# A change to a kernel

A Trainium2 kernel in Tile. Each change is traced through the code before it is run; then its result is given, and at the end why.

## The inputs

From the reference program:

~~~python
D_MODEL = 1024
BATCH = 1
SEQ = 1024
DEPTH = 1
CHUNK = 64
Q_BLOCK = 128
SB_HEADS = 8
SB_HEAD_DIM = 64
SB_WIDTH = SB_HEADS * SB_HEAD_DIM
HG_HEADS = 4
HG_HEAD_DIM = 128
HG_WIDTH = HG_HEADS * HG_HEAD_DIM
N_BRANCH = 2
D_FF = 4 * D_MODEL
IN_COLS = 3 * SB_WIDTH + 4 * HG_WIDTH + N_BRANCH * D_MODEL
EPS = 1e-6
kernel_name = "hybrid_stickbreak_hgrn2_gated_merge"
_drawn_inputs = setup_inputs
def setup_inputs(seed: int = 0) -> dict:
    key = jax.random.key(seed)
    ks = jax.random.split(key, 14)
    f32 = jnp.float32
    def nrm(k, shape, fan_in):
        return jax.random.normal(k, shape, f32) * (fan_in ** -0.5)
    return {
        "x": jax.random.normal(ks[0], (BATCH, SEQ, D_MODEL), f32),
        "norm1_g": 1.0 + 0.05 * jax.random.normal(ks[1], (DEPTH, D_MODEL), f32),
        "w_in": nrm(ks[2], (DEPTH, D_MODEL, IN_COLS), D_MODEL),
        "b_gate": 0.05 * jax.random.normal(ks[3], (DEPTH, N_BRANCH * D_MODEL), f32),
        "lb_logits": 0.5 * jax.random.normal(ks[4], (DEPTH + 1, HG_WIDTH), f32),
        "hg_norm_g": 1.0 + 0.05 * jax.random.normal(ks[5], (DEPTH, HG_WIDTH), f32),
        "w_o_sb": nrm(ks[6], (DEPTH, SB_WIDTH, D_MODEL), SB_WIDTH),
        "w_o_hg": nrm(ks[7], (DEPTH, HG_WIDTH, D_MODEL), HG_WIDTH),
        "w_out": nrm(ks[8], (DEPTH, D_MODEL, D_MODEL), D_MODEL),
        "norm2_g": 1.0 + 0.05 * jax.random.normal(ks[9], (DEPTH, D_MODEL), f32),
        "w_ff1": nrm(ks[10], (DEPTH, D_MODEL, D_FF), D_MODEL),
        "w_ff2": nrm(ks[11], (DEPTH, D_FF, D_MODEL), D_FF),
        "final_g": 1.0 + 0.05 * jax.random.normal(ks[12], (D_MODEL,), f32),
    }
def setup_inputs(seed=0):
    import zlib
    import numpy as np
    out = dict(_drawn_inputs(seed))
    spreads = {}
    factors = {'b_gate': 6.422, 'lb_logits': 2.921, 'hg_norm_g': 3.533}
    for name, (base, spread) in spreads.items():
        noise = np.random.default_rng([zlib.crc32(name.encode()), seed]).standard_normal(out[name].shape)
        drawn = base * np.exp(spread * noise) if base else spread * noise
        out[name] = __import__('jax').numpy.asarray(drawn.astype(out[name].dtype))
    for name, factor in factors.items():
        out[name] = (out[name] * factor).astype(out[name].dtype)
    return out
~~~

## The kernel

This version passes the check below. Parts that the changes do not touch are left out, as marked.

~~~python
from collections import deque
from contextlib import ExitStack
import concourse.bass as bass
import concourse.tile as tile
from concourse import mybir
from concourse._compat import with_exitstack
from concourse.masks import make_identity
F32 = mybir.dt.float32
F32R = mybir.dt.float32r
I32 = mybir.dt.int32
U8 = mybir.dt.uint8
AF = mybir.ActivationFunctionType
# ... lines 13 to 16 left out
P = 128
T = 1024
D = 1024
NT = T // P
KT = D // P
# ... lines 22 to 25 left out
NHG = 4
# ... lines 27 to 30 left out
C_F, C_I, C_QH, C_GH = 1536, 2048, 2560, 3072
C_GA, C_GB = 3584, 4608
# ... lines 33 to 50 left out
):
    nc = tc.nc
    X = x[0]
    OUT = out[0]
    W_IN, W_OSB, W_OHG, W_OUT = w_in[0], w_o_sb[0], w_o_hg[0], w_out[0]
    W_F1, W_F2 = w_ff1[0], w_ff2[0]
    N_FULL, N_HALF = 40, 10
    AHEAD = 2
    cpool = ctx.enter_context(tc.tile_pool(name="consts", bufs=1))
    small = ctx.enter_context(tc.tile_pool(name="small", bufs=2))
    spool = ctx.enter_context(tc.tile_pool(name="slots", bufs=N_FULL))
    hpool = ctx.enter_context(tc.tile_pool(name="halves", bufs=N_HALF))
    wpool = ctx.enter_context(tc.tile_pool(name="wts", bufs=2))
    psum = ctx.enter_context(tc.tile_pool(name="psum", bufs=8, space=PSUM))
    def slot(name, dt=F32):
        return spool.tile([P, 1024], dt, tag="s", name=name)
    def slot_n(name, n, dt=F32):
        if n <= 512:
            return hpool.tile([P, 512], dt, tag="h", name=name)
        return slot(name, dt)
    def bank(name):
        return psum.tile([P, 512], F32, tag="p", name=name)
    class Lane:
        def __init__(self):
            self.ends = []
            self.last = None
            self.gates = ()
# ... lines 78 to 83 left out
    def open_block(name):
        cur[0] = name
        lane = lanes[name]
        lane.gates = (lane.last,)
        if name == "main":
            lane.ends.append(lane.last)
        else:
            ends = lanes["main"].ends
            lane.gates += tuple(ends[-AHEAD : len(ends) - AHEAD + 1])
# ... lines 93 to 103 left out
    def load(dst, src):
        last_load[0] = after(nc.sync.dma_start(dst, src), last_load[0])
# ... lines 106 to 110 left out
    def hi_lo(h, l, src):
        hi_copy(h, src)
        return lo_sub(l, src, h)
    def mul(out, a, b):
        nc.vector.tensor_tensor(out=out, in0=a, in1=b, op=ALU.mult)
    def halves():
        return ((i, slice(i * 512, (i + 1) * 512)) for i in range(2))
# ... lines 118 to 125 left out
    for tb in range(2):
        load_x(tb)
    NPR = 44
    prow = slot_n("prow", P)[0:NPR, 0:P]
    r0 = 0
    for src, n in (
        (norm1_g[0], 8),
        (norm2_g[0], 8),
        (b_gate[0], 16),
        (lb_logits[0], 4),
        (lb_logits[1], 4),
# ... lines 137 to 140 left out
    for tb in (2, 3):
# ... lines 142 to 144 left out
    prm = cpool.tile([P, NPR], F32, tag="prm", name="prm")
    nc.vector.tensor_copy(prm, pt[:, :NPR])
    G1, G2, BG, LB0, LB1, HGN = 0, 8, 16, 32, 36, 40
# ... lines 148 to 183 left out
    class Acts:
        def __init__(self, name):
            self.name = name
            self.t = {}
        def make(self, half, kp):
            self.t[half, kp] = (
                slot(f"{self.name}h{half}{kp}", F32R),
                slot(f"{self.name}l{half}{kp}", F32R),
            )
            return self.t[half, kp]
        def mov(self, kt, half):
            h, l = self.t[half, kt // 2]
            c = (kt % 2) * 512
            return h[:, c : c + 512], l[:, c : c + 512]
# ... lines 198 to 201 left out
    def norm_transpose(acts, half, src, gain0, name, lane):
        for kp in range(KT // 2):
            hi, lo = acts.make(half, kp)
# ... lines 205 to 224 left out
    class Quads:
        def __init__(self):
            self.raw, self.hl, self.s1 = {}, {}, []
# ... lines 228 to 230 left out
        def fill(self, pr, src, name):
# ... lines 232 to 258 left out
        def split(self, i, kp, src, pr=0, n=4):
            if (i, kp) not in self.hl:
                self.hl[i, kp] = tuple(slot(f"sq{n_}{i}{kp}", F32R) for n_ in "hl")
            h, l = (self.part(t, pr, n) for t in self.hl[i, kp])
            self.last_lo = hi_lo(h, l, self.part(src, pr, n))
        def sums(self, pr, n, first=True, then=True):
# ... lines 265 to 275 left out
            for kp in range(2):
                if pr == 0 and first:
                    self.s1.append(slot(f"sq1{kp}"))
                if first:
                    tt(self.s1[kp], r[1, kp], r[1, kp + 2], ALU.add)
                    tt(r[1, kp], r[0, kp], r[1, kp], ALU.subtract)
                    tt(r[0, kp], self.s1[kp], r[0, kp], ALU.subtract)
            for kp in range(2):
                if then:
                    tt(r[0, kp + 2], r[0, kp + 2], r[0, kp], ALU.subtract)
        def sum_form(self, i):
            r = self.raw
            src = {
                6: (r[0, 0], r[0, 1]),
                5: self.s1,
# ... lines 291 to 294 left out
            for kp in range(2):
                self.split(i, kp, src[kp])
        def form(self, i, k, c0=0, n=512):
            h, l = self.hl[i, k // 2]
            c = (k % 2) * 512 + c0
            return h[:, c : c + n], l[:, c : c + n]
    class Unit:
        def __init__(self, name, pieces, wide=False):
            self.name = name
            self.pieces = pieces
            self.wide = wide
            self.raw = None
            self.hl = None
        def load(self):
            if self.raw is not None:
                return
            self.raw = []
            for i, dmas in enumerate(self.pieces):
                r = wpool.tile([P, 1024], F32, tag="raw", name=f"{self.name}r{i}")
                for lo_c, n, src in dmas:
                    kt = src.shape[1]
                    dst = r.rearrange("p (k c) -> p k c", k=kt)
                    load(dst[:, :, lo_c : lo_c + n], src)
                self.raw.append(r)
        def split(self):
            if self.hl is not None:
                return
            self.load()
            self.hl = []
            for i, r in enumerate(self.raw):
                if self.wide:
                    h = slot(f"{self.name}h{i}", F32R)
                    l = slot(f"{self.name}l{i}", F32R)
                else:
                    h = wpool.tile([P, 1024], F32R, tag="whi", name=f"{self.name}h{i}")
                    l = wpool.tile([P, 1024], F32R, tag="wlo", name=f"{self.name}l{i}")
                hi_lo(h, l, r)
                self.hl.append((h, l))
    def cols_unit(name, parts):
        dmas, c = [], 0
        for mat, c0, n in parts:
            dmas.append((c, n, mat[:, c0 : c0 + n].rearrange("(k p) c -> p k c", p=P)))
# ... lines 337 to 343 stand in the diff
        def add(self, units, body):
            self.jobs.append((units, body))
            return len(self.jobs)
        def _start(self):
# ... lines 348 to 354 stand in the diff
            nxt = []
            for us, _ in self.jobs[self.pos + 1 :]:
                nxt += [u for u in us if u.hl is None]
                if len(nxt) >= 2:
                    break
            if nxt:
                nxt[0].split()
            if len(nxt) > 1:
                nxt[1].load()
        def step(self):
            if self.gen is None:
                if self.pos >= len(self.jobs):
                    return False
                self._start()
            open_block("fill")
            if next(self.gen, StopIteration) is StopIteration:
                self.gen = None
                self.pos += 1
            return True
        def advance(self, n, upto):
            for _ in range(n):
                if self.pos >= upto or not self.step():
                    return
        def finish(self, upto):
            while self.pos < upto:
                if not self.step():
                    return
    st = Stream()
    def three(ps, wh, wl, xh, xl, first, last, goes_on=False):
        matmul(ps, wh, xh, start=first, stop=False, skip_group_check=goes_on)
        matmul(ps, wh, xl, start=False, stop=False, skip_group_check=goes_on)
        matmul(ps, wl, xh, start=False, stop=last, skip_group_check=goes_on)
    def proj_half(ps, hl, mov, nk, half, wcol=lambda k: k * P):
        wh, wl = hl
        for kt in range(nk):
            c = wcol(kt)
            xh, xl = mov(kt, half)
            three(ps, wh[:, c : c + P], wl[:, c : c + P], xh, xl, kt == 0, kt == nk - 1)
            if kt % 2 == 1:
                yield
    def proj_jobs(group, acts):
        def body():
            for half in range(2):
                for name, unit, ep in group:
                    ps = bank(f"{name}_{half}")
                    yield from proj_half(ps, unit.hl[0], acts.mov, KT, half)
                    ep(ps, half)
        return st.add([u for _, u, _ in group], body)
    def token_steps(name, unit, acts, tbs, epilogue):
        for tb in tbs:
            ps = bank(f"{name}_{tb}")[:, 0:256]
            for kt in range(KT):
                sh, sl = acts.stat(kt, tb)
                wh, wl = unit.hl[kt // 4]
                cs = slice((kt % 4) * 256, (kt % 4 + 1) * 256)
                three(ps, sh, sl, wh[:, cs], wl[:, cs], kt == 0, kt == KT - 1)
                if kt == 3:
                    yield
            epilogue(ps, tb)
            yield
    def wide_unit(name, mat, c0):
        return Unit(
# ... lines 417 to 431 left out
    xn = Acts("xn")
# ... lines 433 to 437 left out
    vt, qk, osb = {}, {}, {}
    def v_epilogue(quad):
        def ep(ps, tb):
            if tb % 2 == 0:
                vt[quad, tb // 2] = slot(f"V{quad}_{tb // 2}", F32R)
            V = vt[quad, tb // 2].rearrange("p (t h s d) -> p t h s d", t=2, h=4, s=2)
            src = ps.rearrange("p (h d) -> p h d", h=4)
            hi_lo(V[:, tb % 2, :, 0, :], V[:, tb % 2, :, 1, :], src)
# ... lines 446 to 449 left out
    def qk_epilogue(h):
        def ep(ps, half):
            if half == 0:
                qk[h] = tuple(slot(f"{n}{h}", F32R) for n in ("QH", "QL", "KS"))
            QH, QL, KS = qk[h]
            cs = slice(half * 512, (half + 1) * 512)
            hi_copy(KS[0:64, cs], ps[64:128])
            hi_copy(QH[0:64, cs], ps[0:64])
            lo_sub(KS[64:128, cs], ps[64:128], KS[0:64, cs])
            lo_sub(QL[0:64, cs], ps[0:64], QH[0:64, cs])
            for Q in (QH, QL):
                nc.gpsimd.dma_start(Q[64:128, cs].bitcast(F32), Q[0:64, cs].bitcast(F32))
# ... lines 462 to 464 left out
    def v_job(quad):
        unit = v_unit(quad)
# ... lines 467 to 472 left out
    def first_job():
        name, u_qk, ep = qk_item(0)
        u_v = v_unit(0)
        def body():
            v_ep = v_epilogue(0)
            for half in range(2):
                ps = bank(f"{name}_{half}")
                yield from proj_half(ps, u_qk.hl[0], xn.mov, KT, half)
                ep(ps, half)
                if half == 0:
                    u_v.split()
                    yield
                    st.prefetch()
                yield from token_steps("pjv0", u_v, xn, range(4 * half, 4 * half + 4), v_ep)
# ... lines 487 to 496 left out
    def scores(h, qb):
# ... lines 498 to 501 left out
        for s0 in range(0, nk, 512):
# ... lines 503 to 513 left out
            c0, e = int(s0 == 0), m - (s0 + m == nk)
# ... lines 515 to 536 left out
    def turn(h, qb):
# ... lines 538 to 551 left out
        tiles = wTt[h, qc]
# ... lines 553 to 556 left out
        for i, (th, tl) in enumerate(tiles):
# ... lines 558 to 561 left out
            for kb in range(n):
                s0 = (4 * i + kb) * P
# ... lines 564 to 571 left out
        tiles = wTt.pop((h, qc))
# ... lines 573 to 595 left out
    hg, ohg = {}, {}
# ... lines 597 to 600 left out
    def f_epilogue(h):
        def ep(ps, half):
# ... lines 603 to 617 left out
    def i_job(h):
        unit = wide_unit(f"wi{h}", W_IN, C_I + h * P)
        def ep(ps, tb):
            for j in range(2):
                if tb == 0:
                    hg[h + j, "v"] = slot(f"v{h + j}")
                nc.scalar.copy(hg[h + j, "v"][:, tb * P : (tb + 1) * P], ps[:, j * P : (j + 1) * P])
        return st.add([unit], lambda: token_steps(f"pji{h}", unit, xn, range(NT), ep))
    def silu_epilogue(h, key):
        def ep(ps, half):
            t = hg_slot(h, key, half)
            nc.scalar.activation(t, ps, AF.Sigmoid)
            mul(t, ps, t)
        return ep
    j_hg = {}
    for h in range(NHG):
        for key, c0, ep in (
            ("f", C_F, f_epilogue(h)),
            ("q", C_QH, silu_epilogue(h, "q")),
            ("g", C_GH, silu_epilogue(h, "g")),
        ):
# ... lines 639 to 663 left out
    def hg_levels(h):
        dec, k, q = (hg[h, n] for n in ("pp", "k", "q"))
        sc = hg[h, "sc"] = slot(f"sc{h}")
        def scores_of(name):
            open_block("main")
            banks = []
            for half in range(2):
                S = bank(f"{name}_{half}")
                for c in range(4):
                    cs = slice((4 * half + c) * P, (4 * half + c + 1) * P)
                    matmul(S[:, c * P : (c + 1) * P], k[:, cs], q[:, cs], start=True, stop=True)
                banks.append(S)
            return banks
        banks = scores_of(f"sd{h}")
        for half, cs in halves():
            mul(q[:, cs], q[:, cs], dec[:, cs])
        for half, cs in halves():
            mul(chunks(sc[:, cs]), chunks(banks[half]), over_chunks(ident))
        yield
        for l in range(7):
            H = 1 << l
            n = 512 // (2 * H)
            if l < 6:
                banks = scores_of(f"sl{h}_{l}")
            else:
                open_block("main")
                S = bank(f"sl{h}_{l}")
# ... lines 691 to 698 left out
            for half, cs in halves():
# ... lines 700 to 704 left out
                mul(kv[:, :, 0, :], kv[:, :, 0, :], right.to_broadcast([P, n, H]))
                mul(qv[:, :, 1, :], qv[:, :, 1, :], left.to_broadcast([P, n, H]))
                mul(right, right, left)
            if l < 6:
                for half, cs in halves():
# ... lines 710 to 712 left out
            else:
                nc.scalar.copy(
                    chunks(sc)[0:H, :, H:P], S[0:H].rearrange("p (c t) -> p c t", t=H)
                )
            yield
    def hg_tail(h):
        dec, k, q, g, v, sc = (hg.pop((h, n)) for n in ("pp", "k", "q", "g", "v", "sc"))
        fc = small.tile([P, NT], F32, tag="fc", name=f"fc{h}")
        nc.vector.tensor_copy(fc, chunks(dec)[:, :, P - 1])
        kh, qh, ktk, Ss = k, q, dec, k
        open_block("main")
        for half in range(2):
            n = 4 - half
            pk = bank(f"pk{h}_{half}")
            for c in range(n):
                cs = slice((4 * half + c) * P, (4 * half + c + 1) * P)
                transpose(pk[:, c * P : (c + 1) * P], kh[:, cs])
            nc.scalar.copy(ktk[:, half * 512 : half * 512 + n * P], pk[:, : n * P])
        yield
        open_block("main")
        for half in range(2):
            pkv = bank(f"pkv{h}_{half}")
            for j in range(4 - half):
# ... lines 736 to 741 stand in the diff
                else:
                    nc.vector.scalar_tensor_tensor(
                        out=dst,
                        in0=Ss[:, cs],
                        scalar=fc[:, c : c + 1],
                        in1=pkv[:, js],
                        op0=ALU.mult,
                        op1=ALU.add,
                    )
        yield
        ons = []
        for half in range(2):
            open_block("main")
            po = bank(f"pho{h}_{half}")
            ssq = small.tile([P, 4], F32, tag="ssq4", name=f"hss{h}_{half}")
            sq = small.tile([P, P], F32, tag="sq", name=f"hsq{h}_{half}", bufs=1)
            for j in range(4):
                c = 4 * half + j
                cs, js = slice(c * P, (c + 1) * P), slice(j * P, (j + 1) * P)
# ... lines 761 to 766 stand in the diff
            mul(chunks(on), chunks(po), rstd.unsqueeze(2).to_broadcast([P, 4, P]))
            ons.append(on)
            yield
        for half, cs in halves():
            open_block("main")
            pot = bank(f"pot{h}_{half}")
            for j in range(4):
                js = slice(j * P, (j + 1) * P)
                transpose(pot[:, js], ons[half][:, js])
            nc.vector.scalar_tensor_tensor(
                out=g[:, cs],
                in0=pot,
                scalar=prm[:, HGN + h : HGN + h + 1],
                in1=g[:, cs],
                op0=ALU.mult,
                op1=ALU.mult,
            )
            yield
        ohg[h] = g
    class Split:
        def __init__(self, name):
            self.name = name
            self.t = {}
        def put(self, i, src):
            h, l = slot(f"{self.name}h{i}", F32R), slot(f"{self.name}l{i}", F32R)
            hi_lo(h, l, src)
            self.t[i] = (h, l)
        def mov(self, kt, half):
            h, l = self.t[kt]
# ... lines 796 to 860 stand in the diff
    def norm2_token(tb):
        hsrc[tb] = slot(f"hn{tb}")
        r = token_rstd(hres[tb], f"n2_{tb}", hsrc[tb])
        yield
        nc.vector.scalar_tensor_tensor(
            out=hsrc[tb], in0=hres[tb], scalar=r, in1=g2b[0], op0=ALU.mult, op1=ALU.mult
        )
        hd[tb] = dram(f"hd{tb}", [P, D])
        nc.sync.dma_start(hd[tb], hres[tb])
    def wout_job(n):
        cs = slice(n * 512, (n + 1) * 512)
        units = [
            Unit(
                f"wout{n}{i}",
                [[(0, 512, W_OUT[i * 256 : (i + 1) * 256, cs].rearrange("(k p) c -> p k c", p=P))]],
                wide=True,
# ... lines 877 to 889 stand in the diff
                    wh, wl = (w[:, kt % 2 * 512 : (kt % 2 + 1) * 512] for w in units[kt // 2].hl[0])
                    three(ps, sh, sl, wh, wl, kt == 0, kt == KT - 1)
                nc.vector.tensor_tensor(
# ... lines 893 to 913 stand in the diff
        def load(self):
            self.raw = []
            for i in range(2):
                if self.j in (1, 2):
                    r = slot(f"w1_{self.j}r{i}")
                else:
                    r = wpool.tile([P, 1024], F32, tag="raw", name=f"w1_{self.j}r{i}")
                r = r.rearrange("p (k c) -> p k c", k=4)
                src = W_F1[i * 512 : (i + 1) * 512, self.j * 256 : (self.j + 1) * 256]
                load(r, src.rearrange("(k p) c -> p k c", p=P))
                self.raw.append(r)
        def split(self):
            j = self.j
            r0, r1 = self.raw
            c_h, c_l = (
                half(f"b11{n}{j}", F32R).rearrange("p (k c) -> p k c", k=4) for n in "hl"
            )
            hi_lo(c_h, c_l, r0[:, :, 0:P])
            d_h, d_l = (
                wpool.tile([P, 1024], F32R, tag=t, name=f"{t}u{j}").rearrange(
                    "p (k c) -> p k c", k=4
                )
                for t in ("whi", "wlo")
            )
            hi_lo(d_h, d_l, r1)
# ... lines 939 to 943 left out
        def sums(self):
            r0, r1 = self.raw
            b11, b12, b21, b22 = (r[:, :, c : c + P] for r in (r0, r1) for c in (0, P))
            sub(b11, b12, b11)
            sub(b12, b22, b12)
            sub(b22, b22, b11)
            sub(b21, b21, b22)
        def sum_hi(self, i):
            h, l = (
                slot(f"t{i}{n}{self.j}", F32R).rearrange("p (k c) -> p k c", k=4) for n in "hl"
# ... lines 954 to 957 left out
            return nc.scalar.copy(h, self.raw[i])
        def sum_lo(self, i):
            h, l = self.t
            return lo_sub(l, self.raw[i], h)
# ... lines 962 to 964 left out
        def product(self, i, ps, start, stop=False, c0=0, n=512, ks=range(4)):
            open_block("fill")
            wh, wl = self.w[i]
            for k in ks:
                xh, xl = hn.form(i, k, c0, n)
                three(
                    ps[:, c0 : c0 + n], wh[:, k], wl[:, k], xh, xl, start and k == 0, k == 3, True
                )
        def put(self, m, t, n=1):
            dst = ad[self.j // 2][:, m - 1 : m - 1 + n, self.j % 2, :]
            nc.sync.dma_start(dst, t.rearrange("p (m t) -> p m t", m=n))
        def w1(self, c0=0, n=512):
# ... lines 977 to 981 left out
        def w2(self, c0=0, n=512, ks=range(4)):
# ... lines 983 to 987 left out
        def x6(self):
            self.X = bank(f"pX{self.j}")
            self.product(6, self.X, True)
            self.u2 = half(f"u2_{self.j}")
            add(self.u2, self.p1, self.X)
        def y5(self):
            self.Y = bank(f"pY{self.j}")
            self.product(5, self.Y, True)
        def x7(self):
            self.product(7, self.X, False)
            self.a22 = half(f"a22_{self.j}")
            add(self.a22, self.p1, self.X)
            add(self.a22, self.a22, self.Y)
            relu_square(self.a22, self.a22)
            self.put(4, self.a22)
# ... lines 1003 to 1013 left out
        def y3(self):
            self.product(3, self.Y, False, True)
            add(self.u2, self.u2, self.Y)
            relu_square(self.u2, self.u2)
# ... lines 1018 to 1104 left out
        for n, cs in halves():
# ... lines 1106 to 1118 left out
    def down_load(i):
# ... lines 1120 to 1122 left out
        s_, raw = {}, {}
        for m, b0, b1, _ in GROUPS[gi]:
# ... lines 1125 to 1128 left out
                    t = wpool.tile([P, 1024], F32, tag="raw", name=f"w2_{i}{q}")
# ... lines 1130 to 1140 left out
    def down_split(i):
# ... lines 1142 to 1144 left out
        s_, raw = din.pop(i)
        ops[i] = []
        for n_, (m, b0, b1, sign) in enumerate(GROUPS[gi]):
            tag = f"{m}_{c}"
            src = raw[b0]
            if b1 is not None:
                src = raw["12" if m == 3 else b1]
# ... lines 1152 to 1178 left out
    def mlp_down():
        for i, (gi, c) in enumerate(steps):
# ... lines 1181 to 1200 left out
            if i < NT - 1:
                for tb in (0, 1) if i == 0 else (i + 1,):
                    hres[tb] = slot(f"hb{tb}")
                    load(hres[tb], hd[tb])
            if gi == 1 and c == 0:
                gfb[0] = slot("gf")
                load(gfb[0], final_g.partition_broadcast(P))
            if last and c < 4:
# ... lines 1209 to 1212 left out
                mul(hres[2 * c + 1][:, 0:512], hres[2 * c + 1][:, 0:512], gfb[0][:, 0:512])
    u_qk0, u_v0 = st.jobs[0][0]
    norm1_half(0)
    u_qk0.load()
    u_v0.load()
    for tb in range(4, NT):
        load_x(tb)
    hold[0] = last_sq[0]
    u_qk0.split()
    hold[0] = None
    for _ in norm_transpose(xn, 0, xt, G1, "xn", "main"):
        pass
    st.advance(5, 1)
    norm1_half(1)
    lower_bounds()
    st.advance(8, 1)
    for _ in norm_transpose(xn, 1, xt, G1, "xn", "main"):
        pass
    st.finish(j_qk[0])
    n_fill = 9 * (j_hg[0] - j_qk[0]) + 16
# ... lines 1233 to 1237 left out
    for i, it in enumerate(items):
        if i + 1 < len(items):
            weights(*items[i + 1])
        if i + 2 < len(items):
            st.finish(j_qk[items[min(i + 4, len(items) - 1)][0]])
            scores(*items[i + 2])
        want = (i + 1) * n_fill // len(items)
        st.advance(want - done, j_hg[1])
        done = want
        r = turn(*it)
        if ready:
            values(*ready.popleft())
        if r:
            ready.append(r)
    while ready:
# ... lines 1253 to 1273 stand in the diff
                    owed += FILL[h]
                    st.advance(int(owed), upto)
# ... lines 1276 to 1297 stand in the diff
        if tb == NT - 1:
            first[0].w1(0, 256)
        side = norm2_token(tb)
        next(side)
        if tb == NT - 1:
            hn.sums(2, 1, then=False)
        if tb in (4, 5, 6):
            hn.fill(tb - 4, hsrc, "hn")
        if tb == 5:
            hn.sums(0, 1)
        for _ in side:
# ... lines 1309 to 1315 stand in the diff
    for u in first:
        last_evac[0] = after(u.sum_hi(1), last_evac[0])
    first[0].sum_lo(1)
    first[1].w2(0, 256, range(2))
    hn.fill(3, hsrc, "hn")
    first[1].w2(0, 256, range(2, 4))
    for u in first:
        u.w1(256, 256)
    for u in first:
        u.w2(256, 256)
    after(first[1].sum_lo(1), hn.last_lo)
    hn.sums(3, 1, then=False)
    hn.sum_form(6)
    for u in first:
        u.x6()
# ... lines 1331 to 1333 left out
    for u in first:
        u.y5()
    hn.sum_form(7)
    for u in first:
        u.x7()
    hn.sums(2, 2, first=False)
    hn.sum_form(4)
    pairs[2].split()
# ... lines 1342 to 1350 left out
def kernel(**inputs):
# ... lines 1352 to 1354 left out
    from concourse import mybir as _mybir
    from concourse.bass_utils import run_bass_kernel_spmd as _run
    nc = _bacc.Bacc("TRN2", target_bir_lowering=False, num_devices=1)
    arrays, args = {}, []
    for name in _INS:
        a = _np.ascontiguousarray(inputs[name])
        arrays[f"in_{name}_dram"] = a
        args.append(
            nc.dram_tensor(
# ... lines 1364 to 1366 left out
    for i, (shape, dtype) in enumerate(_OUTS):
        dt = _mybir.dt.from_np(_np.dtype(dtype))
        args.append(nc.dram_tensor(f"out_{i}_dram", shape, dt, kind="ExternalOutput").ap())
# ... lines 1370 to 1372 left out
    got = tuple(r.results[0][f"out_{i}_dram"] for i in range(len(_OUTS)))
    return got[0]
~~~

## The check

Each version is built for the chip and then run in the instruction-level simulator with its race detector on. The run must end, and the outputs must be finite and agree with the reference within bounds. A version can fail by a data race, a semaphore race, a deadlock, NaN or inf, wrong values, a read of memory that it has not written, or a refusal by the build. The simulator fills memory that was never written with NaN and refuses most reads of bytes that still belong to an earlier tile. Tile gives a tile its slot at its first write; tiles of one tag take their slots in the order in which the code first writes them, while other ready work may be reordered; a deadlock over slots is found when the kernel is built. The race detector takes semaphore waits and drains, with what follows from them, as order. Queue order serves between TensorE's matmuls and transposes, except in the row-tile case below; on another engine it does not order a compute instruction's write after an earlier compute instruction's read, whatever the distance. It also counts as data races, when nothing orders them, two engines on one PSUM bank and 32-partition quadrant, reads included; two matmuls from different row tiles of one tiling mode into one bank and quadrant; and two Pool instructions in which different Q7 cores both read or both write the same 16 partitions, the cores being counted from each operand's start partition. A wait on an engine's compute instruction covers its earlier compute instructions. Most reads of SBUF or PSUM bytes last written under another tensor's name are refused, padding included.

## Change 1, to the kernel above

~~~diff
--- before.py
+++ after.py
@@ -337,7 +337,8 @@
             c += n
         return Unit(name, [dmas])
     class Stream:
-        def __init__(self):
+        def __init__(self, eager=False):
+            self.eager = eager
             self.jobs = []
             self.pos = 0
             self.gen = None
@@ -348,7 +349,7 @@
             units, body = self.jobs[self.pos]
             for u in units:
                 u.split()
-            if self.pos > 0:
+            if self.pos > 0 or self.eager:
                 self.prefetch()
             self.gen = body()
         def prefetch(self):
@@ -736,6 +737,9 @@
                 c = 4 * half + j
                 cs, js = slice(c * P, (c + 1) * P), slice(j * P, (j + 1) * P)
                 matmul(pkv[:, js], ktk[:, cs], v[:, cs], start=True, stop=True)
+            for j in range(4 - half):
+                c = 4 * half + j
+                cs, js = slice(c * P, (c + 1) * P), slice(j * P, (j + 1) * P)
                 dst = Ss[:, (c + 1) * P : (c + 2) * P]
                 if c == 0:
                     nc.vector.tensor_copy(dst, pkv[:, js])
@@ -761,6 +765,8 @@
                 matmul(po[:, js], sc[:, cs], v[:, cs], start=True, stop=c == 0)
                 if c:
                     matmul(po[:, js], qh[:, cs], Ss[:, cs], start=False, stop=True)
+            for j in range(4):
+                js = slice(j * P, (j + 1) * P)
                 nc.scalar.activation(sq, po[:, js], AF.Square, accum_out=ssq[:, j : j + 1])
             rstd = inv_rms(ssq, 4, 1.0 / P, f"hn{h}_{half}")
             on = slot_n(f"hon{h}_{half}", 512)
@@ -796,65 +802,271 @@
             s = slice(half * 512, (half + 1) * 512)
             return h[:, s], l[:, s]
     a_sb, a_hg = Split("asb"), Split("ahg")
-    mg, gate = {}, {}
     mgs = Acts("ms")
-    def merged_split(half, kp):
-        hi, lo = mgs.make(half, kp)
-        for j, cs in halves():
-            hi_lo(hi[:, cs], lo[:, cs], mg[2 * kp + j][:, half * 512 : (half + 1) * 512])
-    def gate_epilogue(which, cb):
-        def ep(ps, half):
-            if half == 0:
-                gate[which, cb] = slot(f"g{which}{cb}")
-            b = prm[:, BG + which * KT + cb : BG + which * KT + cb + 1]
-            dst = gate[which, cb][:, half * 512 : (half + 1) * 512]
-            nc.scalar.activation(dst, ps, AF.Sigmoid, bias=b)
-        return ep
-    def out_job(which, cp):
-        mat = (W_OSB, W_OHG)[which]
-        src = mat[:, cp * 256 : (cp + 1) * 256].rearrange("(k p) c -> p k c", p=P)
-        unit = Unit(f"wo{which}{cp}", [[(0, 256, src)]])
-        acts = (a_sb, a_hg)[which]
-        def body():
-            if which == 1 and cp == 3:
-                for kp in range(3):
-                    merged_split(1, kp)
-            for half, cs in halves():
-                for j in range(2):
-                    cb = 2 * cp + j
-                    ps = bank(f"py{which}{cb}_{half}")
-                    yield from proj_half(
-                        ps, unit.hl[0], acts.mov, 4, half, lambda k: k * 256 + j * P
-                    )
-                    g = gate[which, cb][:, cs]
-                    if which == 0:
-                        if half == 0:
-                            mg[cb] = slot(f"mg{cb}")
-                        mul(mg[cb][:, cs], ps, g)
-                    else:
-                        mul(g, ps, g)
-                        nc.vector.tensor_tensor(
-                            out=mg[cb][:, cs], in0=mg[cb][:, cs], in1=g, op=ALU.add
-                        )
-                if which == 1 and (half == 0 or cp == 3):
-                    merged_split(half, cp)
-                    if cp == 3:
-                        st.prefetch()
-        return st.add([unit], body)
-    j_out = {}
-    for which in range(2):
-        for cp in range(4):
-            for cb in (2 * cp, 2 * cp + 1):
-                c0 = (C_GA, C_GB)[which] + cb * P
-                u = cols_unit(f"wg{which}{cb}", [(W_IN, c0, P)])
-                proj_jobs([(f"pjg{which}{cb}", u, gate_epilogue(which, cb))], xn)
-            j_out[which, cp] = out_job(which, cp)
-    hres = []
     scratch = ctx.enter_context(
         tc.tile_pool(name="scratch", bufs=1, space=bass.MemoryType.DRAM)
     )
     def dram(name, shape):
         return scratch.tile(shape, F32, tag=name, name=name)
+    def half(name, dt=F32):
+        return hpool.tile([P, 512], dt, tag="h", name=name)
+    def add(out, a, b):
+        nc.vector.tensor_tensor(out=out, in0=a, in1=b, op=ALU.add)
+    def sub(out, a, b):
+        nc.vector.tensor_tensor(out=out, in0=a, in1=b, op=ALU.subtract)
+    pd = [dram(f"pd{cb}", [P, 2, 512]) for cb in range(KT)]
+    gd = [dram(f"gd{cb}", [P, 512]) for cb in range(KT)]
+    yd = [dram(f"yd{cb}", [P, 2, 512]) for cb in range(KT)]
+    md = [dram(f"md{kp}", [P, 2, 512]) for kp in range(KT // 2)]
+    def gate_bias(which, cb):
+        return prm[:, BG + which * KT + cb : BG + which * KT + cb + 1]
+    def gate_cols(which, cb):
+        c0 = (C_GA, C_GB)[which] + cb * P
+        return slice(c0, c0 + P)
+    class RawUnit(Unit):
+        def __init__(self, cb):
+            dmas = [
+                [(0, P, W_IN[:, gate_cols(w, cb)].rearrange("(k p) c -> p k c", p=P))]
+                for w in range(2)
+            ]
+            super().__init__(f"wga{cb}", dmas)
+        def split(self):
+            if self.hl is not None:
+                return
+            self.load()
+            ra, rb = self.raw
+            h, l = (
+                wpool.tile([P, 1024], F32R, tag=t, name=f"{self.name}{t}") for t in ("whi", "wlo")
+            )
+            hi_lo(h, l, ra)
+            sub(rb, ra, rb)
+            sub(rb[:, 512:], rb[:, 512:], rb[:, 0:512])
+            t = slot(f"{self.name}t", F32R)
+            hi_lo(t[:, 0:512], t[:, 512:], rb[:, 512:])
+            self.hl = [(h, l), (t[:, 0:512], t[:, 512:])]
+    def raw_job(cb):
+        u = RawUnit(cb)
+        def steps_of(ps, wt, w0, half_, k0, start):
+            wh, wl = u.hl[wt]
+            for k in range(4):
+                c = (w0 + k) * P
+                xh, xl = xn.mov(k0 + k, half_)
+                three(
+                    ps, wh[:, c : c + P], wl[:, c : c + P], xh, xl, start and k == 0, k == 3, True
+                )
+                if k % 2 == 1:
+                    yield
+        def body():
+            p1, p14, g1 = (half(f"{n}_{cb}") for n in ("p1", "p14", "g1"))
+            ps, p4 = bank(f"pga{cb}"), bank(f"pgq{cb}")
+            yield from steps_of(ps, 0, 0, 0, 0, True)
+            nc.scalar.copy(p1, ps)
+            nc.sync.dma_start(pd[cb][:, 0, :], p1)
+            yield from steps_of(p4, 1, 0, 1, 4, True)
+            add(p14, p1, p4)
+            nc.sync.dma_start(pd[cb][:, 1, :], p14)
+            yield from steps_of(ps, 0, 4, 0, 4, False)
+            nc.scalar.activation(g1, ps, AF.Sigmoid, bias=gate_bias(0, cb))
+            nc.sync.dma_start(gd[cb], g1)
+            if cb >= 4:
+                a_sb.put(cb - 4, osb[cb - 4])
+        return st.add([u], body)
+    forms = {}
+    def sum_forms():
+        raw = {}
+        def whole(i, j, kp):
+            h, l = xn.t[i, 2 * j + kp]
+            nc.gpsimd.dma_start(l, h, accum_op=ALU.add)
+            raw[i, j, kp] = l.bitcast(F32)
+        def split(m, kp, src):
+            forms[m, kp] = tuple(slot(f"gs{n}{m}{kp}", F32R) for n in "hl")
+            hi_lo(*forms[m, kp], src)
+        for i, j in ((1, 0), (1, 1), (0, 0), (0, 1)):
+            for kp in range(2):
+                whole(i, j, kp)
+        yield from range(4)
+        s1, s2 = {}, {}
+        for kp in range(2):
+            s1[kp], s2[kp] = slot(f"gs1{kp}"), slot(f"gs2{kp}")
+            add(s1[kp], raw[1, 0, kp], raw[1, 1, kp])
+            yield
+            sub(s2[kp], s1[kp], raw[0, 0, kp])
+            yield
+            split(6, kp, s2[kp])
+            yield
+        for kp in range(2):
+            split(5, kp, s1[kp])
+            yield
+        for kp in range(2):
+            s3 = slot(f"gs3{kp}")
+            sub(s3, raw[0, 0, kp], raw[1, 0, kp])
+            yield
+            split(7, kp, s3)
+            yield
+        gp[0].load()
+        gp[0].load_sums()
+        for kp in range(2):
+            s4 = slot(f"gs4{kp}")
+            sub(s4, raw[0, 1, kp], s2[kp])
+            yield
+            split(3, kp, s4)
+            yield
+        gp[0].split()
+        gp[1].load()
+    side = []
+    def sb_job(cp):
+        src = W_OSB[:, cp * 256 : (cp + 1) * 256].rearrange("(k p) c -> p k c", p=P)
+        unit = Unit(f"wo0{cp}", [[(0, 256, src)]])
+        def body():
+            if cp == 0:
+                side.append(sum_forms())
+            for j in range(2):
+                cb = 2 * cp + j
+                g1 = half(f"g1r{cb}")
+                load(g1, gd[cb])
+                for i, cs in halves():
+                    ps = bank(f"pys{cb}_{i}")
+                    for _ in proj_half(
+                        ps, unit.hl[0], a_sb.mov, 4, i, lambda k: k * 256 + j * P
+                    ):
+                        next(side[0], None)
+                        yield
+                    if i == 0:
+                        mul(g1, ps, g1)
+                        y = g1
+                    else:
+                        y = half(f"ys{cb}")
+                        nc.scalar.copy(y, ps)
+                    nc.sync.dma_start(yd[cb][:, i, :], y)
+        return st.add([unit], body)
+    j_raw = [raw_job(cb) for cb in range(KT)]
+    j_sb = [sb_job(cp) for cp in range(4)]
+    class GatePair:
+        def __init__(self, cb):
+            self.cb = cb
+        def load(self):
+            cb = self.cb
+            self.raw = [
+                wpool.tile([P, 1024], F32, tag="raw", name=f"wg{cb}r{i}") for i in range(2)
+            ]
+            for i, s_, which in ((0, 0, 0), (0, 1, 1), (1, 1, 1)):
+                load(
+                    self.raw[i][:, s_ * 512 : (s_ + 1) * 512].rearrange("p (k c) -> p k c", k=4),
+                    W_IN[i * 512 : (i + 1) * 512, gate_cols(which, cb)].rearrange(
+                        "(k p) c -> p k c", p=P
+                    ),
+                )
+            self.wo = half(f"wor{cb}")
+            load(
+                self.wo.rearrange("p (k c) -> p k c", k=4),
+                W_OHG[:, cb * P : (cb + 1) * P].rearrange("(k p) c -> p k c", p=P),
+            )
+        def load_sums(self):
+            cb = self.cb
+            self.p, self.y = slot(f"pr{cb}"), slot(f"yr{cb}")
+            for t, d in ((self.p, pd), (self.y, yd)):
+                load(t.rearrange("p (k t) -> p k t", k=2), d[cb])
+        def split(self):
+            cb = self.cb
+            r0, r1 = self.raw
+            s0, s1 = slice(0, 512), slice(512, 1024)
+            sub(r0[:, s0], r0[:, s1], r0[:, s0])
+            sub(r1[:, s0], r1[:, s1], r0[:, s0])
+            h, l = (
+                wpool.tile([P, 1024], F32R, tag=t, name=f"{t}g{cb}") for t in ("whi", "wlo")
+            )
+            hi_lo(h, l, r1)
+            self.w = {6: (h[:, s0], l[:, s0]), 3: (h[:, s1], l[:, s1])}
+            sub(r0[:, s1], r1[:, s1], r0[:, s1])
+            h, l = (slot(f"tg{n}{cb}", F32R) for n in "hl")
+            hi_lo(h, l, r0)
+            self.w.update({5: (h[:, s0], l[:, s0]), 7: (h[:, s1], l[:, s1])})
+            h, l = (half(f"wo{n}{cb}", F32R) for n in "hl")
+            hi_lo(h, l, self.wo)
+            self.hg = h, l
+        def product(self, i, ps, start):
+            open_block("fill")
+            wh, wl = self.w[i]
+            for k in range(4):
+                c = k % 2 * 512
+                xh, xl = (t[:, c : c + 512] for t in forms[i, k // 2])
+                ws = slice(k * P, (k + 1) * P)
+                three(ps, wh[:, ws], wl[:, ws], xh, xl, start and k == 0, k == 3, True)
+        def hg_product(self, i):
+            open_block("fill")
+            ps = bank(f"pyh{self.cb}_{i}")
+            for _ in proj_half(ps, self.hg, a_hg.mov, 4, i):
+                pass
+            return ps
+        def gate(self, t, which):
+            nc.scalar.activation(t, t, AF.Sigmoid, bias=gate_bias(which, self.cb))
+        def x6(self):
+            self.X = bank(f"gX{self.cb}")
+            self.product(6, self.X, True)
+            self.u2 = half(f"gu{self.cb}")
+            add(self.u2, self.p[:, 0:512], self.X)
+        def y5(self):
+            self.Y = bank(f"gY{self.cb}")
+            self.product(5, self.Y, True)
+        def x7(self):
+            self.product(7, self.X, False)
+            p1, p14 = self.p[:, 0:512], self.p[:, 512:1024]
+            add(p1, p1, self.X)
+            add(p1, p1, self.Y)
+            add(p14, p14, self.X)
+            self.gate(p1, 1)
+            self.gate(p14, 0)
+        def late_half(self):
+            ps = self.hg_product(1)
+            p1, p14, y = self.p[:, 0:512], self.p[:, 512:1024], self.y[:, 512:1024]
+            mul(y, y, p14)
+            mul(p1, p1, ps)
+            add(y, y, p1)
+            self.out(1, y)
+        def y3(self):
+            self.product(3, self.Y, False)
+            add(self.u2, self.u2, self.Y)
+            self.gate(self.u2, 1)
+        def early_half(self):
+            ps = self.hg_product(0)
+            y = self.y[:, 0:512]
+            mul(self.u2, self.u2, ps)
+            add(y, y, self.u2)
+            self.out(0, y)
+        def out(self, i, y):
+            kp, j = self.cb // 2, self.cb % 2
+            if i == 1 and kp < 3:
+                nc.sync.dma_start(md[kp][:, j, :], y)
+                return
+            if (i, kp) not in mgs.t:
+                mgs.make(i, kp)
+            h, l = (t[:, j * 512 : (j + 1) * 512] for t in mgs.t[i, kp])
+            hi_lo(h, l, y)
+    def late_merged(kp):
+        r = slot(f"mr{kp}")
+        load(r.rearrange("p (k t) -> p k t", k=2), md[kp])
+        hi_lo(*mgs.make(1, kp), r)
+    gp = [GatePair(cb) for cb in range(KT)]
+    def gates():
+        for cb in range(KT):
+            v = gp[cb]
+            n = gp[cb + 1] if cb + 1 < KT else None
+            v.x6()
+            v.y5()
+            if n:
+                n.split()
+                n.load_sums()
+                if cb + 2 < KT:
+                    gp[cb + 2].load()
+            else:
+                wout_units[0][0].split()
+            v.x7()
+            v.late_half()
+            v.y3()
+            v.early_half()
+    hres = []
+    st2 = Stream(eager=True)
+    wout_units = []
     hn = Quads()
     hsrc, hd = {}, {}
     g2b = [None]
@@ -877,13 +1089,16 @@
             )
             for i in range(4)
         ]
+        wout_units.append(units)
         def body():
             for tb in range(NT):
                 if n == 0:
+                    if tb < 3:
+                        late_merged(tb)
                     hres.append(slot(f"h{tb}"))
                     load(hres[tb], X[tb * P : (tb + 1) * P, :])
                     if tb in AHEAD_AT:
-                        st.prefetch()
+                        st2.prefetch()
                 ps = bank(f"pw{n}_{tb}")
                 for kt in range(KT):
                     sh, sl = mgs.stat(kt, tb)
@@ -893,21 +1108,15 @@
                     out=hres[tb][:, cs], in0=hres[tb][:, cs], in1=ps, op=ALU.add
                 )
                 yield
-        return st.add(units, body)
+        return st2.add(units, body)
     AHEAD_AT = (2, 4, 6)
     for n in range(2):
         j_wout = wout_job(n)
     NPAIR, NCH = FF // 256, FF // 512
     ad = [dram(f"ad{c}", [P, 7, 2, 512]) for c in range(NCH)]
-    def half(name, dt=F32):
-        return hpool.tile([P, 512], dt, tag="h", name=name)
     def relu_square(dst, src):
         nc.scalar.activation(dst, src, AF.Relu)
         nc.scalar.activation(dst, dst, AF.Square)
-    def add(out, a, b):
-        nc.vector.tensor_tensor(out=out, in0=a, in1=b, op=ALU.add)
-    def sub(out, a, b):
-        nc.vector.tensor_tensor(out=out, in0=a, in1=b, op=ALU.subtract)
     class UpPair:
         def __init__(self, j):
             self.j = j
@@ -1253,21 +1462,15 @@
         values(*ready.popleft())
     make_masks()
     st.finish(j_hg[0])
-    FILL = (2.8, 2.8, 2.8, 3, 4)
+    FILL = (3, 3, 3, 3, 3)
     owed = 0.0
-    turns = 0
     for h in range(NHG + 1):
         lev = hg_levels(h) if h < NHG else iter(())
         tail = hg_tail(h - 1) if h > 0 else iter(())
-        upto = (j_hg[2], j_hg[3], j_hg[3] + 2, j_out[0, 1], j_out[0, 3])[h]
+        upto = (j_hg[2], j_hg[3], j_raw[5], j_sb[1], j_sb[3])[h]
         going = True
         while going:
             going = False
-            if h == NHG - 2:
-                p = len(a_sb.t)
-                turns += 1
-                if turns > 3 and p < 4:
-                    a_sb.put(p, osb[p])
             for g in (lev, tail):
                 if next(g, StopIteration) is not StopIteration:
                     going = True
@@ -1276,22 +1479,23 @@
                     owed -= int(owed)
         if h + 1 < NHG:
             st.finish(j_hg[h + 1])
-    st.finish(j_out[0, 3])
-    for h in range(NHG):
-        a_hg.put(h, ohg[h])
-    st.finish(j_out[1, 3])
+        if h > 1:
+            a_hg.put(h - 2, ohg[h - 2])
+    a_hg.put(NHG - 1, ohg[NHG - 1])
+    st.finish(j_sb[3])
+    gates()
     first = pairs[:2]
-    st.finish(j_wout - 2)
-    st.advance(7, j_wout - 1)
+    st2.finish(j_wout - 2)
+    st2.advance(7, j_wout - 1)
     first[0].load()
     first[0].split()
     first[0].sums()
-    st.finish(j_wout - 1)
+    st2.finish(j_wout - 1)
     first[1].load()
     g2b[0] = slot("g2b")
     load(g2b[0], norm2_g[0].partition_broadcast(P))
     for tb in range(NT):
-        st.advance(1, j_wout)
+        st2.advance(1, j_wout)
         if tb == 1:
             first[1].split()
             first[1].sums()
@@ -1309,7 +1513,7 @@
             pass
         if tb == 6:
             hn.sums(1, 1)
-    st.finish(j_wout)
+    st2.finish(j_wout)
     pairs[2].load()
     first[1].w1(0, 256)
     first[0].w2(0, 256)
~~~

### Trace

1. The diff, in order.
 - `Stream` gains `eager`, so a first job can prefetch.
 - `hg_tail` moves the DVE steps after the `pkv` matmuls and the Square calls after the `po` matmuls.
 - `merged_split`, `gate_epilogue` and `out_job` go. In come `RawUnit`, `raw_job`, `sum_forms`, `sb_job`, `GatePair`, `late_merged` and `gates`, with DRAM tiles `pd`, `gd`, `yd`, `md`, tags `s` (40), `h` (10), `raw`/`whi`/`wlo` (2 each) and PSUM `p` (8).
 - `wout_job` moves to `st2`. `half`, `add` and `sub` move up.
 - FILL, `upto` and the `a_sb`/`a_hg` puts change.

2. `Stream`. `j_wout` is now 2, so `st2.finish(j_wout - 2)` is `finish(0)` and does nothing, and `advance(7, 1)` runs job 0. With `eager`, its start splits unit 0 of job 1, and tb 2, 4, 6 split units 1 to 3. Each unit is prepared once.

3. `hg_tail`. For `po`, each j issues a `start=True` matmul and then, where c is not 0, its `start=False` partner before the next j starts. Does the next start spoil it? The Trainium skill's PSUM page says that a start clears bits of the bank and leaves the data, and the pair of j is already complete. For `pkv`, the DVE chain still goes by ascending c; `Ss` overwrites k only after the transposes read it, and Tile orders that. `sq` is rewritten by one engine as before.

4. Block algebra. Let A11, A12 be the two k halves of gate a and A21, A22 those of gate b; B11, B21 are the k halves of token half 0 and B12, B22 those of token half 1.
 - `RawUnit` gives t = A12 - A22 - A11 + A21. `ps` holds P1 = A11B11, later A11B11 + A12B21, and `p14` = P1 + tB22.
 - `GatePair` gives w6 = A11 - A21 + A22, w3 = A22, w5 = A21 - A11, w7 = A22 - A21.
 - The forms are 6: B12+B22-B11, 5: B12+B22, 7: B11-B12, 3: B21-B12-B22+B11.

5. Expansion. P1 + 6 + 5 + 7 = A21B12 + A22B22, gate b, late tokens. p14 + 6 + 7 = A11B12 + A12B22, gate a, late. P1 + 6 + 5 + 3 = A21B11 + A22B21, gate b, early. `gate(p1, 1)`, `gate(p14, 0)` and `gate(u2, 1)` carry the matching biases. `u2` takes P1 before `x7` changes it. `y[0]` arrives already multiplied by `g1`; the late part is multiplied by `p14`. The algebra holds.

6. PSUM flags. `ps` in `raw_job` is started once, read by `nc.scalar.copy(p1, ps)`, then continued with start False, no other start landing in its bank. `X` and `Y` do likewise. On hardware, a synchronised mid-group read is allowed by the same page. `X`, `Y` and one `pyh` need three banks of eight. Each DVE instruction has one PSUM input at most.

7. `raw`/`whi` rotation. At raw job i, prefetch splits i+1 and loads i+2, two raw tiles whose predecessors are spent. At `sb_job` 0, `wo01` is split and `wo02` loaded. `sum_forms` yields 4, 6, 2, 4, 4, so call 17 (first of cp 2) loads `gp[0]`, and call 21 (j=1, i=0 of cp 2) splits it. Does the third `whi` tile block? It waits for cp 2's unit, whose last readers are matmuls issued later. Those need only `wo02`, `a_sb` and banks; `g1r5` was loaded earlier. `ys5` queues behind `woh0`, `wol0` and `wor1` in tag `h`, and `wor1` waits for those matmuls, which do not need `ys5`. No cycle forms.

8. Slots, tag `s`, start of h = 3: xn 16, osb 4, head 3 six, head 2 six, `a_hg` 2, ohg 1, two `wga` tiles: 37. The first put adds two and frees one after `dec` is gone: 38. At h = 4: 8 + 6 + 4 + 1 with xn 16 is 35; the accumulation frees eight. Forms 6 bring 33, forms 5 a peak of 37, forms 7 stay below 39.

9. Slots in `gates`. Entering cb 6: forms 16, `a_hg` 8, own four, mgs 6: 34. The next pair adds four: 38. `x7` frees two `tg`; `make(1,3)` gives 38, `pr` goes, `make(0,3)` gives 39, `yr` goes: 38. At cb 7 the wout unit adds two: at most 40, the exact limit. In wout, mgs 16, units 16 and hres 8 make 40, with `mr` only at tb 0 to 2. It fits on the printed lines.

10. Tag `h` in `gates`: `gu`, current h/l, next `wor`, h, l and one further `wor`: seven of ten.

11. Writers before readers. `pd[cb]` and both slices of `yd[cb]` are stored before `load_sums` of that pair, the first at call 17 and the rest in `gates`. `gd[cb]` is stored by `raw_job`. `md[0..2]` get both j before `late_merged`. `a_sb` is filled by raw jobs 4 to 7, `a_hg` 0 to 2 at h = 2 to 4, 3 afterwards. `gp` and `forms` exist before the generator runs. `mgs` (0, all) and (1, 3) come from `out`.

12. `nc.gpsimd.dma_start(l, h, accum_op=ALU.add)` overwrites xn. All projections reading xn precede `sb_job` 0 and Tile holds the write behind them. Accumulation is legal from GpSimd only, and that is the issuer. No destination element repeats, and each l gets one accumulate.

13. Is the sum kept in full? Both operands are F32R, whereas `qk_epilogue` bitcasts to F32. The Trainium skill's DMA page says a float32r destination always casts, which is legal from GpSimd. If the cast rounds, h + l would lose its low part, and three of four gate blocks would carry a small error. Neither how far the cast rounds nor the bounds of the check are printed. This stays an open risk.

14. Weighing. Rotation, slot totals, algebra and writers close; the totals land on 40 exactly, with some lines left out. The riskiest new access is the accumulating DMA: its ordering is closed by Tile's tracking of l, its precision is not closed. The forecast is a pass, with wrong values as the main alternative.

Verdict before the run: it passes the check (chance of passing: 64 in 100).

### Result

The version passed the check.

## Why change 1 passed

A near version deadlocked:

~~~text
DeadlockException: Deadlock detected!
Tile w1_0r1_7533 (needed by I-7534, InstDMACopy from kernel.py::105) is waiting for a slot of tag 'raw' of pool 'wts' (bufs=2); all of that tag's slots are held by w1_0r0_7531, wout13r0_7503.
If the tiles on a line above must be live at the same time, raise bufs= for their tag or give some of them another tag.
  line 1564, in kernel: with _tile.TileContext(nc) as tc:
~~~

From that version to this one (the hunks that bear on the fault; 6 others are left out):

~~~diff
--- before.py
+++ after.py
@@ -338,5 +338,6 @@
         return Unit(name, [dmas])
     class Stream:
-        def __init__(self):
+        def __init__(self, eager=False):
+            self.eager = eager
             self.jobs = []
             self.pos = 0
@@ -349,5 +350,5 @@
             for u in units:
                 u.split()
-            if self.pos > 0:
+            if self.pos > 0 or self.eager:
                 self.prefetch()
             self.gen = body()
@@ -1052,5 +1066,5 @@
             v.early_half()
     hres = []
-    st2 = Stream()
+    st2 = Stream(eager=True)
     wout_units = []
     hn = Quads()
~~~

The place that could most easily have broken is tag `raw` (bufs=2) when `first[0].load()` takes both slots after `st2.advance(7, j_wout - 1)`.

Here `Stream(eager=True)` and `if self.pos > 0 or self.eager:` make job 0's start split wout10 and load wout11. The calls at tb 2, 4 and 6 then split 11, 12 and 13 and load 12, 13 and nothing. Both raw slots can come free for `w1_0r0` and `w1_0r1`.

In the near version, `if self.pos > 0:` skips that first call. The three calls split 10, 11, 12 and load 11, 12, 13. wout13 stays unsplit until job 1 starts, later in the code. The message names exactly `wout13r0` and `w1_0r0` as holders and `w1_0r1` as waiting.

The cycle likely closes through `hres[7]`. Its load is chained behind `w1_0r1` by `last_load`, and the split tiles of wout13 come after it in tag `s`. The message does not name that part.

The deciding rule comes from the message and the stated slot order: two slots for tag `raw`, taken in order of first write. The block algebra, the DRAM writers and the reused PSUM banks also hold on recount.

The trace in hindsight. The forecast was right, but the deciding place was only half traced. Step 2 ran the prefetch calls ("tb 2, 4, 6 split units 1 to 3") without asking what stays loaded in `raw` at `first[0].load()`, and step 7 ended its rotation before wout.

Step 2 is false in "`advance(7, 1)` runs job 0": it runs seven of the eight tb steps, tb 0 to 6, and `hres[7]` comes later.

Step 14's "Rotation, slot totals, algebra and writers close" therefore claims more than was traced.

Steps 4, 5, 7 and 10 recount correctly. Step 9's peaks, the one at cb 7 as an upper bound, and end totals do too, but its order is off: `add(y, y, p1)` reads `pr` for the last time before `self.out(1, y)` makes (1, 3), so that make can give 37, not 38. The pass settles, for the checker, step 13's precision doubt and the exact 40 of step 9; the chip's rounding is not run. Steps 8 and 9 rest partly on left-out lines, as step 14 says.

To carry over. When jobs move to a new stream whose prefetch skips the first job, count which unit is loaded but unsplit at each later load in the same tag, and compare it with that tag's bufs.
